# A change to a kernel

A Trainium2 kernel in raw Bass for eight cores. Each change is traced through the code before it is run; then its result is given, and at the end why.

## The reference

~~~python
import math
import jax, jax.numpy as jnp
from jax import lax
import numpy as np
D_MODEL = 2048
BATCH = 4
SEQ = 2048
DEPTH = 1
D_MIX = D_MODEL
ATTN_WIDTH = D_MIX // 2
GMLP_WIDTH = D_MIX - ATTN_WIDTH
ATTN_HEAD_DIM = 128
N_ATTN_HEADS = ATTN_WIDTH // ATTN_HEAD_DIM
DIFF_HALF = ATTN_HEAD_DIM // 2
ROPE_DIM = DIFF_HALF // 4
ROPE_THETA = 500000.0
N_GMLP_HEADS = 8
GMLP_HEAD_DIM = GMLP_WIDTH // N_GMLP_HEADS
CHUNK = 128
Q_BLOCK = 128
QK_WIDTH = N_ATTN_HEADS * 2 * DIFF_HALF
IN_WIDTH = 2 * QK_WIDTH + ATTN_WIDTH + 2 * GMLP_WIDTH
D_FF = 5632
CONV_WIDTH = 3
PLE_DIM = 256
EPS = 1e-6
kernel_name = "hybrid_diffattn_gmlp_convffn_encoder"
def rms_norm(x, g):
    xf = x.astype(jnp.float32)
    y = xf * lax.rsqrt(jnp.mean(xf * xf, axis=-1, keepdims=True) + EPS)
    return (y * g.astype(jnp.float32)).astype(x.dtype)
def layer_norm(x, g, b):
    xf = x.astype(jnp.float32)
    mu = jnp.mean(xf, axis=-1, keepdims=True)
    var = jnp.mean(jnp.square(xf - mu), axis=-1, keepdims=True)
    y = (xf - mu) * lax.rsqrt(var + EPS)
    return (y * g.astype(jnp.float32) + b.astype(jnp.float32)).astype(x.dtype)
def rope_tables(positions, dtype):
    inv_freq = ROPE_THETA ** (-jnp.arange(0, ROPE_DIM, 2, dtype=jnp.float32) / ROPE_DIM)
    ang = positions.astype(jnp.float32)[..., None] * inv_freq
    cos = jnp.cos(ang)[:, :, None, None, :].astype(dtype)
    sin = jnp.sin(ang)[:, :, None, None, :].astype(dtype)
    return cos, sin
def apply_partial_rope(t, cos, sin):
    half = ROPE_DIM // 2
    r1 = t[..., :half]
    r2 = t[..., half:ROPE_DIM]
    rotated = jnp.concatenate([r1 * cos - r2 * sin, r2 * cos + r1 * sin], axis=-1)
    return jnp.concatenate([rotated, t[..., ROPE_DIM:]], axis=-1)
def diff_attention(q, k, v, lam, lambda_init, g_subln):
    B, S = q.shape[0], q.shape[1]
    nb = S // Q_BLOCK
    scale = DIFF_HALF ** -0.5
    qb = q.reshape(B, nb, Q_BLOCK, N_ATTN_HEADS, 2, DIFF_HALF).transpose(1, 0, 2, 3, 4, 5)
    def block(qi):
        s = jnp.einsum('bqhcd,bkhcd->bhcqk', qi, k).astype(jnp.float32) * scale
        pr = jax.nn.softmax(s, axis=-1)
        a = pr[:, :, 0] - lam * pr[:, :, 1]
        return jnp.einsum('bhqk,bkhd->bqhd', a.astype(v.dtype), v)
    o = lax.map(block, qb)
    o = o.transpose(1, 0, 2, 3, 4).reshape(B, S, N_ATTN_HEADS, ATTN_HEAD_DIM)
    o = rms_norm(o, g_subln) * (1.0 - lambda_init)
    return o.reshape(B, S, ATTN_WIDTH)
def spatial_gating(u, v, ln_g, ln_b, w_s, b_s):
    B, S = u.shape[0], u.shape[1]
    u = jax.nn.gelu(u, approximate=False)
    v = layer_norm(jax.nn.gelu(v, approximate=False), ln_g, ln_b)
    vc = v.reshape(B, S // CHUNK, CHUNK, N_GMLP_HEADS, GMLP_HEAD_DIM)
    mixed = jnp.einsum('hpq,bcqhd->bcphd', w_s, vc) + b_s.T[None, None, :, :, None]
    return u * mixed.reshape(B, S, GMLP_WIDTH)
def conv_glu_ffn(x, w_up, conv_w, conv_b, w_down):
    h = x @ w_up
    hp = jnp.pad(h, ((0, 0), (1, 1), (0, 0)))
    h = hp[:, :-2] * conv_w[0] + hp[:, 1:-1] * conv_w[1] + hp[:, 2:] * conv_w[2] + conv_b
    g, u = jnp.split(h, 2, axis=-1)
    return (jax.nn.silu(g) * u) @ w_down
def setup_inputs(seed: int = 0) -> dict:
    key = jax.random.key(seed)
    ks = jax.random.split(key, 24)
    f32 = jnp.float32
    nrm = lambda k, shape, s: jax.random.normal(k, shape, f32) * s
    gain = lambda k, shape: 1.0 + 0.05 * jax.random.normal(k, shape, f32)
    L = DEPTH
    x = jax.random.normal(ks[0], (BATCH, SEQ, D_MODEL), f32)
    p = jax.random.normal(ks[1], (DEPTH, BATCH, SEQ, PLE_DIM), f32)
    positions = jnp.broadcast_to(jnp.arange(SEQ, dtype=jnp.int32), (BATCH, SEQ))
    return {
        "x": x,
        "p": p,
        "positions": positions,
        "g_mix": gain(ks[2], (L, D_MODEL)),
        "w_in": nrm(ks[3], (L, D_MODEL, IN_WIDTH), D_MODEL ** -0.5),
        "lambda_q1": nrm(ks[4], (L, DIFF_HALF), 0.1),
        "lambda_k1": nrm(ks[5], (L, DIFF_HALF), 0.1),
        "lambda_q2": nrm(ks[6], (L, DIFF_HALF), 0.1),
        "lambda_k2": nrm(ks[7], (L, DIFF_HALF), 0.1),
        "g_subln": gain(ks[8], (L, ATTN_HEAD_DIM)),
        "gmlp_ln_g": gain(ks[9], (L, GMLP_WIDTH)),
        "gmlp_ln_b": nrm(ks[10], (L, GMLP_WIDTH), 0.02),
        "w_spatial": nrm(ks[11], (L, N_GMLP_HEADS, CHUNK, CHUNK), CHUNK ** -0.5),
        "b_spatial": gain(ks[12], (L, N_GMLP_HEADS, CHUNK)),
        "w_out": nrm(ks[13], (L, D_MIX, D_MODEL), D_MIX ** -0.5),
        "g_ffn": gain(ks[14], (L, D_MODEL)),
        "w_up": nrm(ks[15], (L, D_MODEL, 2 * D_FF), D_MODEL ** -0.5),
        "conv_w": nrm(ks[16], (L, CONV_WIDTH, 2 * D_FF), CONV_WIDTH ** -0.5),
        "conv_b": nrm(ks[17], (L, 2 * D_FF), 0.02),
        "w_down": nrm(ks[18], (L, D_FF, D_MODEL), D_FF ** -0.5),
        "g_ple": gain(ks[19], (L, D_MODEL)),
        "w_ple_gate": nrm(ks[20], (L, D_MODEL, D_MODEL), D_MODEL ** -0.5),
        "w_ple_up": nrm(ks[21], (L, PLE_DIM, D_MODEL), PLE_DIM ** -0.5),
        "g_final": gain(ks[22], (D_MODEL,)),
    }
def reference(x, p, positions, g_mix, w_in, lambda_q1, lambda_k1, lambda_q2, lambda_k2,
              g_subln, gmlp_ln_g, gmlp_ln_b, w_spatial, b_spatial, w_out, g_ffn,
              w_up, conv_w, conv_b, w_down, g_ple, w_ple_gate, w_ple_up, g_final):
    B, S = x.shape[0], x.shape[1]
    cos, sin = rope_tables(positions, x.dtype)
    h = x
    for i in range(DEPTH):
        a = rms_norm(h, g_mix[i])
        z = a @ w_in[i]
        o0, o1, o2, o3 = QK_WIDTH, 2 * QK_WIDTH, 2 * QK_WIDTH + ATTN_WIDTH, 2 * QK_WIDTH + ATTN_WIDTH + GMLP_WIDTH
        q = z[..., :o0].reshape(B, S, N_ATTN_HEADS, 2, DIFF_HALF)
        k = z[..., o0:o1].reshape(B, S, N_ATTN_HEADS, 2, DIFF_HALF)
        v = z[..., o1:o2].reshape(B, S, N_ATTN_HEADS, ATTN_HEAD_DIM)
        gu = z[..., o2:o3]
        gv = z[..., o3:]
        q = apply_partial_rope(q, cos, sin)
        k = apply_partial_rope(k, cos, sin)
        lambda_init = 0.8 - 0.6 * math.exp(-0.3 * i)
        lam = (jnp.exp(jnp.sum(lambda_q1[i].astype(jnp.float32) * lambda_k1[i].astype(jnp.float32)))
               - jnp.exp(jnp.sum(lambda_q2[i].astype(jnp.float32) * lambda_k2[i].astype(jnp.float32)))
               + lambda_init)
        attn_out = diff_attention(q, k, v, lam, lambda_init, g_subln[i])
        gmlp_out = spatial_gating(gu, gv, gmlp_ln_g[i], gmlp_ln_b[i],
                                  w_spatial[i], b_spatial[i])
        mix = jnp.concatenate([attn_out, gmlp_out], axis=-1)
        h = h + mix @ w_out[i]
        h = h + conv_glu_ffn(rms_norm(h, g_ffn[i]), w_up[i], conv_w[i], conv_b[i], w_down[i])
        gate = jax.nn.sigmoid(rms_norm(h, g_ple[i]) @ w_ple_gate[i])
        h = h + (p[i] @ w_ple_up[i]) * gate
    return rms_norm(h, g_final)
~~~

## The kernel

This version passes the check below. Parts that the changes do not touch are left out, as marked.

~~~python
import itertools
import math
import types
from contextlib import ExitStack
import numpy as np
import concourse.bass as bass
import concourse.mybir as mybir
from concourse.bass_utils import run_bass_kernel_spmd
F32 = mybir.dt.float32
BF16 = mybir.dt.bfloat16
I32 = mybir.dt.int32
AF = mybir.ActivationFunctionType
ALU = mybir.AluOpType
AX = mybir.AxisListType
D = 2048
S = 2048
NOWN = 1024
# ... lines 18 to 31 left out
class Reg:
    __slots__ = ("w", "r", "name")
    def __init__(self, name=""):
        self.w = None
        self.r = {}
        self.name = name
class DSem:
    def __init__(self, sem):
        self.sem = sem
        self.cnt = 0
class Eng:
    def __init__(self, name):
        self.name = name
        self.items = []
        self.sem = None
        self.cnt = 0
# ... lines 48 to 50 left out
class Plan:
# ... lines 52 to 57 left out
    def new_dsem(self):
        d = DSem(self.newsem())
        self.dsems.append(d)
        return d
    def _waits(self, e, reads, writes):
        deps = {}
        def add(tok):
            if tok is None:
                return
            sem, val = tok
            k = id(sem)
            if k in deps:
                if deps[k][1] < val:
                    deps[k] = (sem, val)
            else:
                deps[k] = (sem, val)
# ... lines 74 to 80 left out
        for k, (sem, val) in deps.items():
# ... lines 82 to 86 left out
            waits.append((sem, val))
# ... lines 88 to 97 left out
    def op(self, en, fn, reads=(), writes=(), inc=True):
        e = self.E[en]
        if e.sem is None or (e.cnt >= EPOCH and not e.pending):
            e.sem = self.newsem()
            e.owned.add(id(e.sem))
            e.cnt = 0
        waits = self._waits(e, reads, writes)
        tok = (e.sem, e.cnt + 1)
        e.items.append((waits, _freeze(fn), ("inc", e.sem) if inc else None))
# ... lines 107 to 112 left out
    def dma(self, en, fn, dsem, reads=(), writes=(), after=()):
        e = self.E[en]
        waits = self._waits(e, reads, list(writes) + list(after))
        dsem.cnt += 16
        tok = (dsem.sem, dsem.cnt)
        e.items.append((waits, _freeze(fn), ("dma", dsem.sem)))
        self._mark(tok, reads, writes)
    def inherit(self, new, olds):
        for o in olds:
            for tok in ([o.w] if o.w else []) + list(o.r.values()):
                k = id(tok[0])
                if k not in new.r or new.r[k][1] < tok[1]:
                    new.r[k] = tok
    def barrier(self, engines=("pe", "act", "dve", "pool", "sp")):
        toks = []
        for n, e in self.E.items():
            assert not e.pending
            if e.sem is not None and e.cnt > 0:
                toks.append((e.sem, e.cnt))
        for d in self.dsems:
            if d.cnt > 0:
                toks.append((d.sem, d.cnt))
        for n in engines:
            e = self.E[n]
            waits = []
            for sem, val in toks:
                k = id(sem)
# ... lines 140 to 144 left out
                waits.append((sem, val))
            if waits:
                e.items.append((waits, None, None))
    def replay(self, en, eng):
        for waits, fn, post in self.E[en].items:
            for sem, val in waits:
                eng.wait_ge(sem, val)
# ... lines 152 to 154 left out
            if post is not None:
                ins.then_inc(post[1], 1 if post[0] == "inc" else 16)
GROUPS = (15, 15, 14)
NB = 342
BLK = ((0, 342), (342, 342), (684, 342))
NT = 1026
def build_nc():
# ... lines 162 to 169 stand in the diff
    gcols_d = din("gcols", [128, 4, 16])
    lncols_d = din("lncols", [128, 2, 8])
    gsub_d = din("gsub", [128, 1])
    lamv_d = din("lamv", [128, 4, 64])
    wsT_d = din("wsT", [128, 8, 128])
    bsb_d = din("bsb", [128, 8, 128])
    cw_d = din("cw", [128, 88, 4])
    wq_d = din("wq", [8, 128, 2048])
    wk_d = din("wk", [8, 128, 2048])
    wv_d = din("wv", [2, 4, 128, 2048])
    wu_d = din("wu", [8, 128, 2048])
    wgv_d = din("wgv", [2, 4, 128, 2048])
# ... lines 182 to 188 left out
    with ExitStack() as es:
        big = es.enter_context(nc.sbuf_tensor("big", [128, TOTAL], F32))
        ps = es.enter_context(nc.psum_tensor("ps", [128, 8, 512], F32))
        sems = [es.enter_context(nc.semaphore("s%d" % i)) for i in range(100)]
        P = Plan(sems)
# ... lines 194 to 199 left out
        def V(o, dt, *dims):
            n = 1
            for d_ in dims:
                n *= d_
            assert o % 4 == 0
            if dt == F32 or dt == I32:
                ap = big[:, o // 4:o // 4 + n]
                if dt == I32:
                    ap = ap.bitcast(I32)
            else:
                ap = big[:, o // 4:o // 4 + (n + 1) // 2].bitcast(BF16)
                if n % 2:
                    ap = ap[:, 0:n]
            if len(dims) == 2:
                ap = ap.rearrange("p (a b) -> p a b", a=dims[0])
            elif len(dims) == 3:
                ap = ap.rearrange("p (a b c) -> p a b c", a=dims[0], b=dims[1])
            return ap
# ... lines 218 to 223 left out
        NW = 6
        ZW = carve(NW * 4096)
        ZT = carve(2 * 4128)
        ZR = carve(4128)
        ZRO = carve(4128)
# ... lines 229 to 234 left out
        lncols = V(carve(64), F32, 2, 8)
        gsubc = V(carve(32), F32, 8)[:, 0:1]
        lams = V(carve(32), F32, 8)
        neglam = lams[:, 4:5]
        wsTb = V(carve(2048), BF16, 8, 128)
# ... lines 240 to 245 left out
        xga = V(Z1, BF16, 16, 1152)
        xgb = V(Z2, BF16, 16, 1024)
        kT = V(Z3, BF16, 8, 2048)
# ... lines 249 to 252 left out
        mixG = uT
        XS = [V(Z4 + i * 4096, F32, 1024) for i in range(4)]
        SQ = [V(Z6 + i * 4096, F32, 1024) for i in range(2)]
        ACC = [V(Z6 + 8192 + i * 4096, F32, 1024) for i in range(2)]
        TC = V(ZT, F32, 1032)
        TS = V(ZT + 4128, F32, 1032)
        rown = V(ZR, F32, 1032)
        roth = V(ZRO, F32, 1024)
        KS = [V(ZS + i * 2080, BF16, 1040) for i in range(3)]
        RT = [V(Z5 + i * 4096, F32, 1024) for i in range(4)]
        gel = V(Z2, BF16, 9, 1024)
        biash = V(Z2 + 18432, F32, 8, 128)
        ut = [V(Z2 + 22528 + i * 4128, F32, 1032) for i in range(2)]
        to = Z5 + 16384
        posi = V(to, I32, 16)
        posf = V(to + 64, F32, 16)
        invf = V(to + 128, F32, 8)
        lamv = V(to + 160, F32, 4, 64)
# ... lines 271 to 287 left out
        Rb = [Reg("bank%d" % i) for i in range(8)]
# ... lines 289 to 296 left out
        def pe(out, lhsT, rhs, start, stop, reads, writes, inc):
            P.op("pe", lambda e: e.matmul(out, lhsT=lhsT, rhs=rhs, start=start, stop=stop), reads=reads, writes=writes, inc=inc)
        def act(out, in_, func, reads, writes, **kw):
            P.op("act", lambda e: e.activation(out=out, in_=in_, func=func, **kw), reads=reads, writes=writes)
        def tt(out, a, b, op, reads, writes, en="dve"):
            P.op(en, lambda e: e.tensor_tensor(out=out, in0=a, in1=b, op=op), reads=reads, writes=writes)
        def stt(out, a, sc, b, op0, op1, reads, writes):
            P.op("dve", lambda e: e.scalar_tensor_tensor(out=out, in0=a, scalar=sc, in1=b, op0=op0, op1=op1), reads=reads, writes=writes)
        def tsc(out, a, s1, s2, op0, op1, reads, writes, en="dve"):
            if s2 is None:
                P.op(en, lambda e: e.tensor_scalar(out=out, in0=a, scalar1=s1, scalar2=None, op0=op0), reads=reads, writes=writes)
            else:
                P.op(en, lambda e: e.tensor_scalar(out=out, in0=a, scalar1=s1, scalar2=s2, op0=op0, op1=op1), reads=reads, writes=writes)
# ... lines 310 to 321 stand in the diff
        gr = []
        a0_ = 0
        for n_ in GROUPS:
            gr.append((a0_, n_))
            a0_ += n_
        ffn_order = []
        for gi, (p0, npr) in enumerate(gr):
# ... lines 329 to 332 left out
        for kind, gi, p in ffn_order:
            if kind == "up":
                WU += [wup_d[p], wup_d[44 + p]]
            else:
                p0, npr = gr[gi]
                WU += [wdn_d[j, :, p0:p0 + npr, :] for j in range(16)]
        WU += [wg_d[t] for t in range(16)]
        class Slot:
            def __init__(self, o):
                self.o = o
                self.reg = Reg("w")
                self.ds = P.new_dsem()
        wfree = [Slot(ZW + i * 4096) for i in range(NW)]
# ... lines 346 to 358 stand in the diff
            assert len(got) == n
            wuse[0] += n
            return got
        def release(sls):
            for sl in sls:
                wfree.append(sl)
            pump()
# ... lines 366 to 374 left out
        cr = {}
        def cload(nm, dst, src, en="sp", after=()):
            cr[nm] = Reg(nm)
            P.dma(en, lambda e: e.dma_start(out=dst, in_=src), P.new_dsem(), writes=[cr[nm]], after=after)
        cload("gcols", gcols, gcols_d)
        DS_x = [P.new_dsem() for _ in range(4)]
        x_i = [0]
        sq_i = [0]
        R_XS = [Reg() for _ in range(4)]
        R_SQ = [Reg() for _ in range(2)]
# ... lines 385 to 396 stand in the diff
            if i == 0:
                act(ACC[a], XS[s], AF.Square, [R_XS[s]], [R_ACC[a]])
            else:
                q = sq_i[0] % 2
                sq_i[0] += 1
                act(SQ[q], XS[s], AF.Square, [R_XS[s]], [R_SQ[q]])
                tt(ACC[a], ACC[a], SQ[q], ALU.add, [R_SQ[q]], [R_ACC[a]])
# ... lines 404 to 413 stand in the diff
            sq_i[0] += 1
            act(SQ[q], XS[s], AF.Square, [R_XS[s]], [R_SQ[q]])
            dst = ACC[a][:, i * 128:i * 128 + 128]
            P.op("dve", lambda e: e.tensor_reduce(out=dst, in_=SQ[q].rearrange("p (k n) -> p n k", k=8), axis=AX.X, op=ALU.add),
                 reads=[R_SQ[q]], writes=[R_ACC[a]])
            if i == 1:
                tt(ACC[a][:, 0:128], ACC[a][:, 0:128], ACC[a][:, 128:256], ALU.add, [], [R_ACC[a]])
# ... lines 421 to 425 left out
        def rstd_bcast(acc, R_acc, n, dst, R_dst, b, scale=1.0 / D):
            pe(ps[:, b, 0:n], onesf, acc, True, True, [R_acc, R_c], [Rb[b]], True)
            tsc(dst, ps[:, b, 0:n], scale, EPS, ALU.mult, ALU.add, [Rb[b]], [R_dst])
            lnexp(dst, R_dst)
        def rstd_tok(acc, R_acc, ntile, t0, R_dst, b):
            for t in range(ntile):
                pe(ps[:, b, t:t + 1], acc[:, t * 128:(t + 1) * 128], onesf[:, 0:1], True, True, [R_acc, R_c], [Rb[b]], t == ntile - 1)
            dst = rtok[:, t0:t0 + ntile]
            tsc(dst, ps[:, b, 0:ntile], 1.0 / D, EPS, ALU.mult, ALU.add, [Rb[b]], [R_dst])
            lnexp(dst, R_dst)
        R_ang = Reg("ang")
        R_lam = Reg("lam")
        def angles():
# ... lines 439 to 462 left out
        def rope_tables(t0, n, col0, rstd, R_r, R_t):
            for tab, (src, dst) in enumerate(((cosT, TC), (sinT, TS))):
                b = 6 + tab
                for i in range((n + 127) // 128):
                    r = rep_i[0] % 2
                    rep_i[0] += 1
                    m = min(128, n - i * 128)
                    cpy(rep[r], src[:, t0 + i, :].unsqueeze(1).broadcast_to([128, 16, 8]), [R_ang], [R_rep[r]])
                    pe(ps[:, b, i * 128:i * 128 + m], rep[r].rearrange("p a b -> p (a b)"), identf[:, 0:m], True, True,
                       [R_rep[r], R_c], [Rb[b]], True)
                tt(dst[:, col0:col0 + n], ps[:, b, 0:n], rstd, ALU.mult, [Rb[b], R_r], [R_t])
        ks_i = [0]
        R_KS = [Reg() for _ in range(3)]
        DS_k = [P.new_dsem() for _ in range(3)]
# ... lines 477 to 480 left out
        def move(s, pieces, n, dstT, R_list, col, after):
            rg = Reg()
            for d0, hh, s0, m in pieces:
                P.dma("sp", lambda e: e.dma_start(out=dstT[d0:d0 + m, hh, col:col + n], in_=KS[s][s0:s0 + m, 0:n]), DS_k[s],
                      reads=[R_KS[s]], after=after)
                R_list[hh].append(rg)
            rg.w = (DS_k[s].sem, DS_k[s].cnt)
        def rope_pieces(which):
            return [(64 * (ch % 2) + 48 + 8 * which, ch // 2, ch * 8, 8) for ch in range(16)]
        def rest_pieces(j):
            out = []
            for ch in range(16):
                a0, a1 = max(128 * j, 48 * ch), min(128 * j + 128, 48 * ch + 48)
# ... lines 494 to 500 stand in the diff
            sl = {}
            def mm(t, bi):
                if t not in sl:
                    (sl[t],) = take()
                wt = V(sl[t].o, BF16, 16, 128)
                x0, m = blocks[bi]
                b = banksets[t % len(banksets)][bi]
                for kc in range(16):
                    pe(ps[:, b, 0:m], wt[:, kc, :], xg[:, kc, x0:x0 + m], kc == 0, kc == 15, [sl[t].reg] + xr(x0, m, kc), [Rb[b]], kc == 15)
# ... lines 510 to 514 left out
            def epi(t):
                if t == 0:
                    return
                if t == 1:
                    s1, s2 = kslot(), kslot()
                    p1, r1 = span(0)
                    p2, r2 = span(1)
                    cs, sn = TC[:, 0:n], TS[:, 0:n]
                    tt(v3(rt[0]), p1, v3(cs), ALU.mult, r1 + R_t, [R_rt[0]])
                    tt(v3(rt[1]), p1, v3(sn), ALU.mult, r1 + R_t, [R_rt[1]])
                    tt(v3(rt[2]), p2, v3(sn), ALU.mult, r2 + R_t, [R_rt[2]])
                    tt(v3(rt[3]), p2, v3(cs), ALU.mult, r2 + R_t, [R_rt[3]])
                    tt(KS[s1][:, 0:n], rt[0][:, 0:n], rt[2][:, 0:n], ALU.subtract, [R_rt[0], R_rt[2]], [R_KS[s1]])
                    move(s1, rope_pieces(0), n, dstT, R_list, col, after)
                    tt(KS[s2][:, 0:n], rt[3][:, 0:n], rt[1][:, 0:n], ALU.add, [R_rt[3], R_rt[1]], [R_KS[s2]])
                    move(s2, rope_pieces(1), n, dstT, R_list, col, after)
                    return
                s = kslot()
# ... lines 533 to 553 stand in the diff
            ws = [V(sl.o, BF16, 4, 512) for sl in sls]
            for t in tiles:
                b = bankset[vb_i[0] % len(bankset)]
                vb_i[0] += 1
                for kc in range(16):
                    pe(ps[:, b, :], xg[:, kc, t * 128:(t + 1) * 128], ws[kc // 4][:, kc % 4, :], kc == 0, kc == 15,
                       [sls[kc // 4].reg] + xr(t * 128, 128, kc), [Rb[b]], kc == 15)
                    if t == tiles[-1] and kc % 4 == 3:
                        release([sls[kc // 4]])
                epi(t, b)
                if hook is not None:
                    hook()
        R_V = [[Reg() for _ in range(2)] for _ in range(16)]
        R_rtok = [Reg() for _ in range(5)]
        def v_epi(hf_, t0, en):
            def epi(t, b):
                T = t0 + t
                dst = Vt[:, T, hf_ * 512:(hf_ + 1) * 512]
                if en == "act":
                    act(dst, ps[:, b, :], AF.Copy, [Rb[b], R_rtok[T // 4]], [R_V[T][hf_]], scale=rtok[:, T:T + 1])
                else:
                    tsc(dst, ps[:, b, :], rtok[:, T:T + 1], None, ALU.mult, None, [Rb[b], R_rtok[T // 4]], [R_V[T][hf_]])
            return epi
# ... lines 577 to 579 left out
            return f
        xrb, xra = xr_of(R_xgb), xr_of(R_xga)
        R_roth = [Reg(), Reg()]
        R_rown = [Reg(), Reg(), Reg()]
        R_tco = [Reg(), Reg()]
        R_tca = [Reg(), Reg(), Reg()]
        R_kT = [[[] for _ in range(8)] for _ in range(2)]
# ... lines 587 to 615 stand in the diff
        own_work.append(lambda: own_rstd(1))
        own_work.append(lambda: own_rstd(2))
        def own_rstd(bk):
            a = (0, 1, 0)[bk]
            n, nt = (512, 512, 2)[bk], (4, 4, 1)[bk]
            dst = rown[:, bk * 512:bk * 512 + n]
            rstd_bcast(ACC[a][:, 0:n], R_ACC[a], n, dst, R_rown[bk], 4)
            rstd_tok(ACC[a][:, 0:nt * 128], R_ACC[a], nt, 4 * bk if bk < 2 else 16, R_rtok[bk] if bk < 2 else R_rtok[4], 5)
# ... lines 624 to 640 stand in the diff
        cload("lncols", lncols, lncols_d)
# ... lines 642 to 656 stand in the diff
            for k in range(4):
                hh = 4 * i + k
                stt(biash[:, hh, :], ps[:, 4 + i, k * 128:(k + 1) * 128], lncols[:, 1, hh:hh + 1], biash[:, hh, :], ALU.mult, ALU.add,
                    [Rb[4 + i], cr["lncols"]], [R_bias])
        R_gel = [Reg() for _ in range(9)]
        R_bn = Reg("bn")
        bnst = V(ZRO, F32, 9, 2, 6)
# ... lines 664 to 668 left out
        def gv_epi(hf_):
            def epi(t, b):
                dst = gel[:, t, hf_ * 512:(hf_ + 1) * 512]
                ridx = t // 4
                T = t if t < 8 else 16
                act(dst, ps[:, b, :], AF.Gelu, [Rb[b], R_rtok[ridx if t < 8 else 4]], [R_gel[t]], scale=rtok[:, T:T + 1])
                P.op("dve", lambda e: e.bn_stats(out=bnst[:, t, hf_, :], in_=dst), reads=[R_gel[t]], writes=[R_bn])
# ... lines 676 to 683 stand in the diff
        R_u = [Reg() for _ in range(8)]
        for r in R_u:
            P.inherit(r, R_SQ + R_ACC)
# ... lines 687 to 693 stand in the diff
            for bi, (x0, m) in enumerate(BLK):
                for kc in range(16):
                    pe(ps[:, bs[bi], 0:m], wt[:, kc, :], xga[:, kc, x0:x0 + m], kc == 0, kc == 15, [sl.reg] + xra(x0, m, kc), [Rb[bs[bi]]],
                       kc == 15)
            release([sl])
# ... lines 699 to 704 stand in the diff
        vn_work = list(range(9))
        def vn_hook():
            for t in vn_work[:2]:
                P.op("dve", lambda e: e.tensor_scalar(out=gel[:, t, :], in0=gel[:, t, :], scalar1=bnmv[:, t, 0:1], scalar2=mr[:, t:t + 1],
                                                      op0=ALU.subtract, op1=ALU.mult), reads=[R_bn], writes=[R_gel[t]])
            del vn_work[:2]
        RQ = [ut[0], ut[1], V(ZRO + 640, F32, 342), V(ZRO + 640 + 1376, F32, 342)]
# ... lines 712 to 717 stand in the diff
            wt = V(sl0[t].o, BF16, 16, 128)
            bs = TB[t % 2]
            for bi, (x0, m) in enumerate(BLK):
                for kc in range(16):
                    pe(ps[:, bs[bi], 0:m], wt[:, kc, :], xga[:, kc, x0:x0 + m], kc == 0, kc == 15, [sl0[t].reg] + xra(x0, m, kc),
                       [Rb[bs[bi]]], kc == 15)
            release([sl0[t]])
# ... lines 725 to 731 left out
        for bi, (x0, m) in enumerate(BLK):
            for which, (tab, base, s, op) in enumerate(((TS, 0, s1, ALU.subtract), (TC, 1, s2, ALU.add))):
                tmp, R_tmp = RQ[2 + which], R_RQ[2 + which]
# ... lines 735 to 737 left out
                else:
                    tt(KS[s][:, x0:x0 + m], tmp, ut[1][:, x0:x0 + m], ALU.add, [R_ut[1], R_tmp], [R_KS[s]])
        move(s1, rope_pieces(0), NT, qT, R_qm, 0, R_XS)
        move(s2, rope_pieces(1), NT, qT, R_qm, 0, R_XS)
        for t in range(2, 8):
            q_mm(t)
            s = kslot()
# ... lines 745 to 768 stand in the diff
        hx = ut[0][:, 0:16].rearrange("p (a b) -> p a b", a=8)
        tt(hx, ps[:, 6, 0:16].rearrange("p (a b) -> p a b", a=8), lncols[:, 0, :].unsqueeze(2).broadcast_to([128, 8, 2]), ALU.mult,
           [Rb[6], cr["lncols"]], [R_ut[0]])
        tt(hx, hx, biash[:, :, 0:2], ALU.add, [R_bias], [R_ut[0]])
        tt(mixG[:, :, 1024:1026], mixG[:, :, 1024:1026], hx, ALU.mult, [R_ut[0]], R_u)
# ... lines 774 to 784 stand in the diff
        R_XO = [Reg(), Reg()]
        for r in R_XO:
            P.inherit(r, R_KS)
        R_ss, R_r0, R_r1, R_q2, R_hsq = [Reg() for _ in range(5)]
# ... lines 789 to 795 stand in the diff
            P.inherit(r, oldh)
        units = [(b, hh) for b in range(3) for hh in range(8)]
        LAG = 3
        def emit_qk(k):
            (b, hh), kt = units[k // 16], k % 16
            s = k % 2
            rq = R_qm[hh] + (R_kT[0][hh] if kt < 8 else R_kT[1][hh]) if kt in (0, 8) else []
# ... lines 803 to 834 left out
        def post_b(u):
            b, hh = units[u]
# ... lines 837 to 842 left out
        def wout_gen(b, ob, late=None):
            for j in range(16):
                (sl,) = take()
                wt = V(sl.o, BF16, 16, 128)
                bk = ob[j % len(ob)]
                for kc in range(16):
                    src = mixA if kc < 8 else mixG
# ... lines 850 to 913 left out
        for _ in wout_gen(2, [0, 1, 2, 3, 4, 5], late):
            pass
        R_rf = Reg("rffn")
        def ffn_rstd():
            P.inherit(R_rf, [R_q2, R_hsq])
            for b in range(3):
                acc, Ra = (hacc[:, b * NB:(b + 1) * NB], R_hacc[b]) if b < 2 else (hacc2, R_r1)
                bk = 6 + b % 2
# ... lines 922 to 1030 left out
        for j in range(16):
# ... lines 1032 to 1046 left out
            t_, R_t = gt[s], R_gt[s]
# ... lines 1048 to 1055 left out
        for j in range(16):
            hd = h[:, j, 0:1024]
            tt(hd, hd, rffn[:, 0:1024], ALU.mult, [R_rf], [R_h[j][0]], "pool" if j % 3 == 2 else "dve")
            P.dma("sp", lambda e: e.dma_start(out=y_d[j], in_=hd), P.new_dsem(), reads=[R_h[j][0]])
        assert wuse[0] == len(WU) and wnext[0] == len(WU), (wuse[0], wnext[0], len(WU))
        P.barrier()
        for n_, e_ in P.E.items():
            assert not e_.pending, n_
        with nc.Block() as block:
            @block.tensor
            def _(eng):
                P.replay("pe", eng)
            @block.scalar
            def _(eng):
                P.replay("act", eng)
            @block.vector
            def _(eng):
                P.replay("dve", eng)
            @block.gpsimd
            def _(eng):
                P.replay("pool", eng)
            @block.sync
            def _(eng):
                P.replay("sp", eng)
    return nc
def make_in_maps(inp):
    x = np.asarray(inp["x"], np.float32)
    p = np.asarray(inp["p"], np.float32)[0]
    pos = np.asarray(inp["positions"], np.int32)
    sq = lambda k: np.ascontiguousarray(np.asarray(inp[k], np.float32)[0])
    ca = np.ascontiguousarray
# ... lines 1087 to 1091 left out
    lncols = ca(np.stack([cols(sq("gmlp_ln_g")), cols(sq("gmlp_ln_b"))], axis=1))
    gsub = ca(sq("g_subln").reshape(128, 1))
    lamv = rep(np.stack([sq("lambda_q1"), sq("lambda_k1"), sq("lambda_q2"), sq("lambda_k2")]))
    invf = rep((500000.0 ** (-np.arange(0, 16, 2, dtype=np.float32) / 16)).astype(np.float32))
# ... lines 1096 to 1103 left out
    wq, wk = ftiles(w_in[:, 0:1024][:, perm]), ftiles(w_in[:, 1024:2048][:, perm])
    wv, wu, wgv = ttiles(w_in[:, 2048:3072]), ftiles(w_in[:, 3072:4096]), ttiles(w_in[:, 4096:5120])
    wo, wup, wg = ftiles(w_out), ftiles(w_up), ftiles(w_gate)
    wdn = ca(w_down.reshape(44, 128, 16, 128).transpose(2, 1, 0, 3))
    wpu = ca(w_pleup.reshape(2, 128, D).transpose(1, 0, 2))
    ws = sq("w_spatial")
# ... lines 1110 to 1115 stand in the diff
        b, hf = c // 2, c % 2
        if hf == 0:
            xl, pl, posl, wsl, bsl, taps = x[b], p[b, :NOWN], pos[b], ws, bs, (0, 1, 2)
        else:
            xl, pl, posl = x[b, ::-1], p[b, ::-1][:NOWN], pos[b, ::-1]
# ... lines 1121 to 1127 stand in the diff
            "wq": wq, "wk": wk, "wv": wv, "wu": wu, "wgv": wgv, "wo": wo, "wup": wup, "wdn": wdn, "wg": wg, "wpu": wpu,
        })
    return maps
def assemble(results):
    out = np.empty((4, S, D), np.float32)
    for c in range(8):
        b, hf = c // 2, c % 2
# ... lines 1135 to 1145 left out
~~~

## The check

Each version is built for the chip and then run in the instruction-level simulator with its race detector on. The run must end, and the outputs must be finite and agree with the reference within bounds. A version can fail by a data race, a semaphore race, a deadlock, NaN or inf, wrong values, a read of memory that it has not written, or a refusal by the build. The simulator fills memory that was never written with NaN and refuses most reads of bytes that still belong to an earlier tile.

## Change 1, to the kernel above

~~~diff
--- before.py
+++ after.py
@@ -162,8 +162,9 @@
     nc = bass.Bass("TRN2", target_bir_lowering=False, dynamic_dma_scratch_size=4096)
     def din(name, shape, dt=F32):
         return nc.dram_tensor(name, list(shape), dt, kind="ExternalInput").ap()
-    xo_d = din("xo", [128, 16, 1024])
-    xa_d = din("xa", [128, 16, 1152])
+    xo_d = din("xo", [2, 8, 128, 1024])
+    xa_d = din("xa", [2, 8, 128, 1024])
+    xh_d = din("xh", [2, 128, 1024])
     pT_d = din("pT", [128, 2, NOWN])
     pos_d = din("pos", [128, 16], I32)
     invf_d = din("invf", [128, 8])
@@ -310,12 +311,11 @@
         def cpy(out, a, reads, writes, en="dve"):
             P.op(en, lambda e: e.tensor_copy(out=out, in_=a), reads=reads, writes=writes)
         WU = []
-        WU += [wk_d[t] for t in range(8)]
-        WU += [wv_d[hf_, u] for hf_ in range(2) for u in range(4)]
-        WU += [wk_d[t] for t in range(8)]
-        WU += [wv_d[hf_, u] for hf_ in range(2) for u in range(4)]
-        WU += [wgv_d[hf_, u] for hf_ in range(2) for u in range(4)]
-        WU += [wu_d[t] for t in range(8)]
+        def four(w, a, b):
+            return [w[a, u] for u in range(4)] if b is None else [w[t] for t in range(a, b)]
+        WU += four(wk_d, 0, 4) + four(wv_d, 0, None) + four(wk_d, 4, 8) + four(wv_d, 1, None)
+        WU += four(wk_d, 0, 4) + four(wv_d, 0, None) + four(wk_d, 4, 8) + four(wv_d, 1, None)
+        WU += four(wu_d, 0, 4) + four(wgv_d, 0, None) + four(wu_d, 4, 8) + four(wgv_d, 1, None)
         WU += [wq_d[t] for t in range(8)]
         for _ in range(3):
             WU += [wo_d[t] for t in range(16)]
@@ -346,13 +346,13 @@
         wlive = []
         wnext = [0]
         wuse = [0]
-        def pump():
-            while wfree and wnext[0] < len(WU):
+        def pump(limit=1000, reads=()):
+            while wfree and wnext[0] < min(limit, len(WU)):
                 sl = wfree.pop(0)
                 src = WU[wnext[0]]
                 wnext[0] += 1
                 dst = V(sl.o, BF16, 2048) if len(src.shape) == 2 else V(sl.o, BF16, src.shape[1], 128)
-                P.dma("pool", lambda e: e.dma_start(out=dst, in_=src), sl.ds, writes=[sl.reg])
+                P.dma("pool", lambda e: e.dma_start(out=dst, in_=src), sl.ds, reads=reads, writes=[sl.reg])
                 wlive.append(sl)
         def take(n=1):
             got = wlive[wuse[0]:wuse[0] + n]
@@ -385,12 +385,16 @@
         R_ACC = [Reg(), Reg()]
         R_xgb = [[Reg() for _ in range(16)] for _ in range(2)]
         R_xga = [[Reg() for _ in range(16)] for _ in range(3)]
-        def load_piece(xd, c0, dst, R_dst, a, i):
+        x_q = []
+        def x_issue(src):
             s = x_i[0] % 4
             x_i[0] += 1
+            P.dma("sp", lambda e: e.dma_start(out=XS[s], in_=src), DS_x[s], writes=[R_XS[s]])
+            x_q.append(s)
+        def load_piece(c0, dst, R_dst, a, i):
+            s = x_q.pop(0)
             k0, k1 = 2 * i, 2 * i + 1
             xs = XS[s].rearrange("p (a b) -> p a b", a=2)
-            P.dma("sp", lambda e: e.dma_start(out=xs, in_=xd[:, k0:k0 + 2, c0:c0 + 512]), DS_x[s], writes=[R_XS[s]])
             act(dst[:, k0, c0:c0 + 512], xs[:, 0, :], AF.Copy, [R_XS[s], cr["gcols"]], [R_dst[i]], scale=gcols[:, 0, k0:k0 + 1])
             tsc(dst[:, k1, c0:c0 + 512], xs[:, 1, :], gcols[:, 0, k1:k1 + 1], None, ALU.mult, None, [R_XS[s], cr["gcols"]],
                 [R_dst[8 + i]])
@@ -404,10 +408,8 @@
             if i == 7:
                 tt(ACC[a][:, 0:512], ACC[a][:, 0:512], ACC[a][:, 512:1024], ALU.add, [], [R_ACC[a]])
         def load_halo(a, i):
-            s = x_i[0] % 4
-            x_i[0] += 1
+            s = x_q.pop(0)
             xs = XS[s].rearrange("p (a b) -> p a b", a=8)
-            P.dma("sp", lambda e: e.dma_start(out=xs, in_=xa_d[:, 8 * i:8 * i + 8, 1024:1152]), DS_x[s], writes=[R_XS[s]])
             tt(xga[:, 8 * i:8 * i + 8, 1024:1152], xs, gcols[:, 0, 8 * i:8 * i + 8].unsqueeze(2).broadcast_to([128, 8, 128]), ALU.mult,
                [R_XS[s], cr["gcols"]], [R_xga[2][0]])
             q = sq_i[0] % 2
@@ -494,7 +496,7 @@
                 if a0 < a1:
                     out.append((64 * (ch % 2) + a0 - 48 * ch, ch // 2, a0 - 128 * j, a1 - a0))
             return out
-        def qk_proj(xg, xr, blocks, rstd, R_r, R_t, dstT, R_list, col, banksets, rt, R_rt, after, first=1, hook=None, mid=None):
+        def qk_proj(xg, xr, blocks, rstd, R_r, R_t, dstT, R_list, col, banksets, rt, R_rt, after):
             n = sum(m for _, m in blocks)
             w = blocks[0][1]
             nb = len(blocks)
@@ -533,21 +535,15 @@
                 p1, r1 = span(t)
                 tt(v3(KS[s]), p1, v3(rstd), ALU.mult, r1 + R_r, [R_KS[s]])
                 move(s, rest_pieces(t - 2), n, dstT, R_list, col, after)
-            for bi in range(nb):
-                for t in range(first):
-                    mm(t, bi)
-            if mid is not None:
-                mid()
-            for t in range(first):
-                release([sl[t]])
-                epi(t)
-            for t in range(first, 8):
+            def tile(t):
                 for bi in range(nb):
                     mm(t, bi)
                 release([sl[t]])
                 epi(t)
-                if hook is not None:
-                    hook()
+            def done(t):
+                release([sl[t]])
+                epi(t)
+            return mm, done, tile
         vb_i = [0]
         def tok_proj(xg, xr, tiles, epi, bankset, hook=None):
             sls = take(4)
@@ -587,29 +583,56 @@
         R_qm = [[] for _ in range(8)]
         R_RT = [Reg() for _ in range(4)]
         DB = [(0, 1), (2, 3), (4, 5)]
-        pump()
+        own_src = [xa_d[bk, i] for bk in range(2) for i in range(8)] + [xh_d[i] for i in range(2)]
+        pump(2)
+        for i in range(3):
+            x_issue(xo_d[0, i])
+        cload("pos", posi, pos_d)
+        cload("invf", invf, invf_d)
+        cload("lamv", lamv, lamv_d)
+        cload("gsub", gsubc, gsub_d)
+        oth_src = [xo_d[bk, i] for bk in range(2) for i in range(8)][3:] + own_src
+        angles()
+        def next_x():
+            if oth_src:
+                x_issue(oth_src.pop(0))
+        def rt_bcast_o(bk):
+            rstd_bcast(ACC[bk][:, 0:512], R_ACC[bk], 512, roth[:, bk * 512:(bk + 1) * 512], R_roth[bk], 6)
+            rstd_tok(ACC[bk][:, 0:512], R_ACC[bk], 4, 8 + 4 * bk, R_rtok[2 + bk], 7)
+        def tables_o(bk):
+            rope_tables(8 + 4 * bk, 512, bk * 512, roth[:, bk * 512:(bk + 1) * 512], R_roth[bk], R_tco[bk])
+        mm, done, tile = qk_proj(xgb, xrb, [(0, 512), (512, 512)], roth, R_roth, R_tco, kT, R_kT[1], 1024, DB, RT, R_RT, [])
         for i in range(8):
-            load_piece(xo_d, 0, xgb, R_xgb[0], 0, i)
-            if i == 1:
-                cload("pos", posi, pos_d)
-                cload("invf", invf, invf_d)
-                cload("lamv", lamv, lamv_d)
-                cload("gsub", gsubc, gsub_d)
-        for i in range(8):
-            load_piece(xo_d, 512, xgb, R_xgb[1], 1, i)
-        angles()
-        def oth_mid():
-            for bk in range(2):
-                dst = roth[:, bk * 512:(bk + 1) * 512]
-                rstd_bcast(ACC[bk][:, 0:512], R_ACC[bk], 512, dst, R_roth[bk], 6 + bk)
-            for bk in range(2):
-                rope_tables(8 + 4 * bk, 512, bk * 512, roth[:, bk * 512:(bk + 1) * 512], R_roth[bk], R_tco[bk])
-            for bk in range(2):
-                rstd_tok(ACC[bk][:, 0:512], R_ACC[bk], 4, 8 + 4 * bk, R_rtok[2 + bk], 6 + bk)
+            next_x()
+            load_piece(0, xgb, R_xgb[0], 0, i)
+            if i == 3:
+                pump(3, reads=[R_xgb[0][3]])
+            if i == 6:
+                pump(4, reads=[R_xgb[0][6]])
+        for t in range(3):
+            mm(t, 0)
+        for i in range(4):
+            next_x()
+            load_piece(512, xgb, R_xgb[1], 1, i)
+        rt_bcast_o(0)
+        pump(6, reads=[R_xgb[1][2]])
+        for i in range(4, 8):
+            if i < 7:
+                next_x()
+            load_piece(512, xgb, R_xgb[1], 1, i)
+        tables_o(0)
+        mm(0, 1)
+        mm(1, 1)
+        rt_bcast_o(1)
+        tables_o(1)
+        done(0)
+        done(1)
+        mm(2, 1)
+        done(2)
         own_work = []
         for bk in range(2):
             for i in range(8):
-                own_work.append(lambda bk=bk, i=i: load_piece(xa_d, bk * 512, xga, R_xga[bk], bk, i))
+                own_work.append(lambda bk=bk, i=i: load_piece(bk * 512, xga, R_xga[bk], bk, i))
         own_work.append(lambda: load_halo(0, 0))
         own_work.insert(16, lambda: own_rstd(0))
         own_work.append(lambda: load_halo(0, 1))
@@ -624,17 +647,25 @@
         def own_hook():
             if own_work:
                 own_work.pop(0)()
-        qk_proj(xgb, xrb, [(0, 512), (512, 512)], roth, R_roth, R_tco, kT, R_kT[1], 1024, DB, RT, R_RT, [], first=3, hook=own_hook,
-                mid=oth_mid)
-        for r in R_tca:
-            P.inherit(r, R_tco)
+                next_x()
+        for _ in range(3):
+            next_x()
+        tile(3)
+        own_hook()
+        P.inherit(R_tca[0], R_tco)
+        P.inherit(R_tca[1], R_tco)
+        P.inherit(R_tca[2], R_tco)
         early = [R_ang, R_lam]
         for hf_ in range(2):
             for t in range(8):
                 P.inherit(R_V[8 + t][hf_], early)
-            tok_proj(xgb, xrb, range(8), v_epi(hf_, 8, "act"), [0, 1, 2, 3], hook=own_hook)
+        tok_proj(xgb, xrb, range(8), v_epi(0, 8, "act"), [6, 7], hook=own_hook)
+        for t in range(4, 8):
+            tile(t)
+            own_hook()
+        tok_proj(xgb, xrb, range(8), v_epi(1, 8, "act"), [6, 7], hook=own_hook)
         while own_work:
-            own_work.pop(0)()
+            own_hook()
         R_bias = Reg("bias")
         oldb = R_xgb[0] + R_xgb[1]
         P.inherit(R_bias, oldb)
@@ -642,15 +673,24 @@
         cload("cw", cw, cw_d)
         cload("wsT", wsTb, wsT_d, "pool")
         P.dma("sp", lambda e: e.dma_start(out=biash, in_=bsb_d), P.new_dsem(), writes=[R_bias])
-        def own_mid():
-            for bk in range(3):
-                n = (512, 512, 2)[bk]
-                rope_tables((0, 4, 8)[bk], n, bk * 512, rown[:, bk * 512:bk * 512 + n], R_rown[bk], R_tca[bk])
-        qk_proj(xga, xra, [(0, 512), (512, 512)], rown, R_rown, R_tca, kT, R_kT[0], 0, DB, RT, R_RT, [], first=2, mid=own_mid)
+        mm, done, tile = qk_proj(xga, xra, [(0, 512), (512, 512)], rown, R_rown, R_tca, kT, R_kT[0], 0, DB, RT, R_RT, [])
+        for t in range(2):
+            mm(t, 0)
+            mm(t, 1)
+        for bk in range(3):
+            n = (512, 512, 2)[bk]
+            rope_tables((0, 4, 8)[bk], n, bk * 512, rown[:, bk * 512:bk * 512 + n], R_rown[bk], R_tca[bk])
+        done(0)
+        done(1)
+        tile(2)
+        tile(3)
         for hf_ in range(2):
             for t in range(8):
                 P.inherit(R_V[t][hf_], R_RT)
-            tok_proj(xga, xra, range(8), v_epi(hf_, 0, "act"), [0, 1, 2, 3])
+        tok_proj(xga, xra, range(8), v_epi(0, 0, "act"), [6, 7])
+        for t in range(4, 8):
+            tile(t)
+        tok_proj(xga, xra, range(8), v_epi(1, 0, "act"), [6, 7])
         for i in range(2):
             pe(ps[:, 4 + i, :], onesb, wsTb[:, 4 * i:4 * i + 4, :].rearrange("p a b -> p (a b)"), True, True, [R_c, cr["wsT"]],
                [Rb[4 + i]], True)
@@ -676,8 +716,6 @@
                 if hf_ == 1:
                     P.op("dve", lambda e: e.bn_aggr(out=bnmv[:, t, :], in_=bnst[:, t, :, :].rearrange("p a b -> p (a b)")), writes=[R_bn])
             return epi
-        for hf_ in range(2):
-            tok_proj(xga, xra, range(9), gv_epi(hf_), [6, 7, 0, 1, 2, 3])
         R_ut = [Reg(), Reg()]
         for r in R_ut:
             P.inherit(r, oldb)
@@ -687,7 +725,7 @@
         TB = [(0, 1, 2), (3, 4, 5)]
         def b3(ap, m=NB):
             return ap[:, 0:3 * m].rearrange("p (a b) -> p a b", a=3)
-        for t in range(8):
+        def gu_tile(t):
             (sl,) = take()
             wt = V(sl.o, BF16, 16, 128)
             bs = TB[t % 2]
@@ -699,6 +737,10 @@
             u = t % 2
             tt(b3(ut[u]), ps[:, bs[0]:bs[0] + 3, 0:NB], b3(rown), ALU.mult, [Rb[i] for i in bs] + R_rown, [R_ut[u]])
             act(uT[:, t, 0:NT], ut[u][:, 0:NT], AF.Gelu, [R_ut[u]], [R_u[t]])
+        for hf_ in range(2):
+            for t in range(4):
+                gu_tile(4 * hf_ + t)
+            tok_proj(xga, xra, range(9), gv_epi(hf_), [6, 7])
         tsc(mr, bnmv[:, :, 1], EPS, None, ALU.add, None, [], [R_bn])
         lnexp(mr, R_bn)
         R_RQ = [R_ut[0], R_ut[1], Reg(), Reg()]
@@ -712,6 +754,24 @@
         for r in (R_RQ[2], R_RQ[3]):
             P.inherit(r, R_roth)
         R_qb = [[Reg() for _ in range(3)] for _ in range(8)]
+        sp_i = [0]
+        def spatial():
+            if sp_i[0] >= 16:
+                return
+            grp, hh = sp_i[0] // 8, sp_i[0] % 8
+            b = (6, 7)[sp_i[0] % 2]
+            sx, R_sx = SPT[sp_i[0] % 2], R_SPT[sp_i[0] % 2]
+            sp_i[0] += 1
+            for k in range(4):
+                t = 4 * grp + k
+                pe(ps[:, b, k * 128:(k + 1) * 128], gel[:, t, hh * 128:(hh + 1) * 128], wsTb[:, hh, :], True, True,
+                   [R_gel[t], cr["wsT"]], [Rb[b]], k == 3)
+            stt(sx.rearrange("p (a b) -> p a b", a=4), ps[:, b, :].rearrange("p (a b) -> p a b", a=4), lncols[:, 0, hh:hh + 1],
+                biash[:, hh, :].unsqueeze(1).broadcast_to([128, 4, 128]), ALU.mult, ALU.add, [Rb[b], R_bias, cr["lncols"]], [R_sx])
+            dst = mixG[:, hh, grp * 512:(grp + 1) * 512]
+            tt(dst, dst, sx, ALU.mult, [R_sx], [R_u[hh]])
+        SPT = [V(ZRO, F32, 512), V(ZRO + 2048, F32, 512)]
+        R_SPT = [Reg(), Reg()]
         sl0 = {}
         def q_mm(t):
             (sl0[t],) = take()
@@ -745,24 +805,16 @@
             bs = TB[t % 2]
             tt(b3(KS[s]), ps[:, bs[0]:bs[0] + 3, 0:NB], b3(rown), ALU.mult, [Rb[i] for i in bs] + R_rown, [R_KS[s]])
             move(s, rest_pieces(t - 2), NT, qT, R_qm, 0, R_XS)
-            vn_hook()
-        while vn_work:
-            vn_hook()
-        sb_i = [0]
-        for grp in range(2):
-            for hh in range(8):
-                b = (6, 7)[sb_i[0] % 2]
-                u = sb_i[0] % 2
-                sb_i[0] += 1
-                for k in range(4):
-                    t = 4 * grp + k
-                    pe(ps[:, b, k * 128:(k + 1) * 128], gel[:, t, hh * 128:(hh + 1) * 128], wsTb[:, hh, :], True, True,
-                       [R_gel[t], cr["wsT"]], [Rb[b]], k == 3)
-                tmp = ut[u][:, 0:512].rearrange("p (a b) -> p a b", a=4)
-                stt(tmp, ps[:, b, :].rearrange("p (a b) -> p a b", a=4), lncols[:, 0, hh:hh + 1],
-                    biash[:, hh, :].unsqueeze(1).broadcast_to([128, 4, 128]), ALU.mult, ALU.add, [Rb[b], R_bias, cr["lncols"]], [R_ut[u]])
-                dst = mixG[:, hh, grp * 512:(grp + 1) * 512]
-                tt(dst, dst, ut[u][:, 0:512], ALU.mult, [R_ut[u]], [R_u[hh]])
+            if t == 2:
+                while vn_work:
+                    vn_hook()
+                for r in R_SPT:
+                    P.inherit(r, [R_bn] + R_RQ[2:] + R_roth)
+            else:
+                for _ in range(3):
+                    spatial()
+        while sp_i[0] < 16:
+            spatial()
         for hh in range(8):
             pe(ps[:, 6, 2 * hh:2 * hh + 2], gel[:, 8, hh * 128:(hh + 1) * 128], wsTb[:, hh, 0:2], True, True, [R_gel[8], cr["wsT"]], [Rb[6]],
                hh == 7)
@@ -774,11 +826,17 @@
         R_h = [[Reg() for _ in range(3)] for _ in range(16)]
         DS_h = [P.new_dsem() for _ in range(4)]
         oldh = R_xga[0] + R_xga[1] + R_xga[2] + oldb + R_gel + R_ut + [R_bias]
-        for i in range(4):
-            P.dma("sp", lambda e: e.dma_start(out=h[:, 4 * i:4 * i + 4, :], in_=xa_d[:, 4 * i:4 * i + 4, 0:NT]), DS_h[i], after=oldh)
-            for j in range(4 * i, 4 * i + 4):
-                for b in range(3):
-                    R_h[j][b].w = (DS_h[i].sem, DS_h[i].cnt)
+        for bk in range(2):
+            for i in range(8):
+                src = xa_d[bk, i].rearrange("p (a b) -> p a b", a=2)
+                P.dma("sp", lambda e: e.dma_start(out=h[:, 2 * i:2 * i + 2, bk * 512:(bk + 1) * 512], in_=src), DS_h[bk], after=oldh)
+        for i in range(2):
+            src = xh_d[i].rearrange("p (a b) -> p a b", a=8)[:, :, 0:2]
+            P.dma("sp", lambda e: e.dma_start(out=h[:, 8 * i:8 * i + 8, 1024:1026], in_=src), DS_h[2], after=oldh)
+        for j in range(16):
+            R_h[j][0].w = (DS_h[0].sem, DS_h[0].cnt)
+            R_h[j][1].r = {0: (DS_h[0].sem, DS_h[0].cnt), 1: (DS_h[1].sem, DS_h[1].cnt)}
+            R_h[j][2].r = {1: (DS_h[1].sem, DS_h[1].cnt), 2: (DS_h[2].sem, DS_h[2].cnt)}
         R_P = [Reg() for _ in range(6)]
         for r in R_P:
             P.inherit(r, R_tca)
@@ -789,7 +847,7 @@
         for r in (R_ss, R_r0, R_r1):
             P.inherit(r, R_rown)
         for r in (R_q2, R_hsq):
-            P.inherit(r, [R_bn] + R_roth + R_RQ[2:])
+            P.inherit(r, [R_bn] + R_roth + R_RQ[2:] + R_SPT)
         hacc = V(ZE, F32, 684)
         R_hacc = [Reg(), Reg()]
         for r in R_hacc:
@@ -1110,6 +1168,10 @@
     bs = sq("b_spatial")
     cwv = sq("conv_w")
     cbv = sq("conv_b")
+    def xpieces(t, n):
+        k = 1024 // n
+        f = t.T.reshape(16 // k, k, 128, t.shape[0] // n, n)
+        return ca(f.transpose(3, 0, 2, 1, 4).reshape(t.shape[0] // n, 16 // k, 128, 1024))
     fm = lambda t: ca(t.T.reshape(-1, 128, t.shape[0]).transpose(1, 0, 2))
     maps = []
     for c in range(8):
@@ -1121,7 +1183,7 @@
             wsl, bsl, taps = ws[:, ::-1, ::-1], bs[:, ::-1], (2, 1, 0)
         cw4 = np.stack([cwv[taps[0]], cwv[taps[1]], cwv[taps[2]], cbv], axis=-1)
         maps.append({
-            "xo": fm(xl[1024:]), "xa": fm(xl[:1152]), "pT": fm(pl),
+            "xo": xpieces(xl[1024:], 512), "xa": xpieces(xl[:1024], 512), "xh": xpieces(xl[1024:1152], 128)[0], "pT": fm(pl),
             "pos": ca(posl.reshape(16, 128).T.astype(np.int32)), "invf": invf,
             "gcols": gcols, "lncols": lncols, "gsub": gsub, "lamv": lamv,
             "wsT": ca(np.transpose(wsl, (2, 0, 1))), "bsb": rep(ca(bsl)), "cw": ca(cw4.reshape(88, 128, 4).transpose(1, 0, 2)),
~~~

### Trace

1. The diff in order.
 - Inputs: `xo`/`xa` become `[2, 8, 128, 1024]` pieces; `xh` `[2, 128, 1024]` is new.
 - `WU` is reordered in fours (wk, wv, wk, wv; then wu, wgv, wu, wgv).
 - `pump` gains `limit` and `reads`.
 - The x load splits into `x_issue` (DMA into `XS[s]`, `s` queued in `x_q`) and `load_piece`/`load_halo`, which pop `x_q`.
 - `qk_proj` returns `mm, done, tile`.
 - The other-half phase is hand-ordered over banks 0-7; `own_hook` also calls `next_x`, after three extra `next_x` calls.
 - `tok_proj` moves to banks 6, 7 between tiles 3 and 4.
 - `gu_tile` precedes each gv pass.
 - `spatial` uses `SPT` in `ZRO` instead of `ut`.
 - The `h` reload uses 18 DMAs on three `DS_h` semaphores.
 - `xpieces` is added on the host.

2. Host layout. For `xa`, n = 512 and k = 2: `t.T` is (2048, 1024), reshaped to (8, 2, 128, 2, 512), transposed to (2, 8, 128, 2, 512), then to (2, 8, 128, 1024). Piece (bk, i) holds chunks 2i and 2i+1 of column block bk, which is what `xs[:, 0, :]` and `xs[:, 1, :]` expect. For `xh`, k = 8: (2, 8, 128, 1, 128) becomes (1, 2, 128, 1024), and `[0]` gives (2, 128, 1024). `x_issue` copies [128, 1024] into an fp32 [128, 1024] view, so shapes match.

3. Weights. `pump(2)`, `pump(3)`, `pump(4)`, `pump(6)` leave four loads issued before `mm(0..2, 0)` takes three, and six afterwards. `done(0)`, `done(1)`, `done(2)` release three slots, `tile(3)` one more, so ten loads are issued when `tok_proj` does `take(4)` on entries 4 to 7, which are `wv_d[0]`. The next four entries are wk 4-7, then `wv_d[1]`. The take order follows `WU`, also for wu 0-3, wgv 0, wu 4-7, wgv 1. The assertion `len(got) == n` holds here.

4. The x queue. Can an issue reach a slot whose piece has not yet been consumed? There are four slots, `s = x_i[0] % 4`. Three pieces are issued at the start: 0, 1, 2 in slots 0, 1, 2. In the first loop, i = 0 issues piece 3 to slot 3 and consumes piece 0; i = 1 issues piece 4 to slot 0, after `load_piece` has recorded its reads of `R_XS[0]`. At i = 7 the issue is piece 10 to slot 2, and piece 7 is consumed. Three are pending after each trip, so this part is sound.

5. The second block. `range(4)` issues pieces 11 to 14 and consumes 8 to 11. `range(4, 8)` issues only for i = 4, 5, 6, that is pieces 15, 16, 17, and consumes 12 to 15. The count is 18 issued, 16 consumed, two pending: piece 16 = `xa_d[0, 0]` in slot 0 and piece 17 = `xa_d[0, 1]` in slot 1. `oth_src` includes `own_src`, so these issues are real.

6. Before `tile(3)` stands `for _ in range(3): next_x()`. It issues piece 18 to slot 2, 19 to slot 3 and 20 to 20 % 4 = slot 0. No `own_work` item has run yet; the first runs in the `own_hook()` after `tile(3)`. So five pieces are pending in four slots, and piece 20 = `xa_d[0, 4]` is issued over piece 16. Does a register stop it? `writes=[R_XS[0]]` can only wait on accesses already recorded, here piece 16's DMA. The reader of piece 16 is not yet in the plan, so nothing can wait for it.

7. What the first hook then reads: `load_piece(0, xga, R_xga[0], 0, 0)` pops slot 0 and waits for `R_XS[0].w`, now the token of piece 20 (DS_x[0] pieces 0, 4, 8, 12, 16, 20, so 96). The full 96 means piece 20's data has landed; the Trainium skill's DMA page says that a semaphore at its full increment marks all data landed. `xga` chunks 0 and 1 thus receive x chunks 8 and 9, scaled by `gcols` of chunks 0 and 1.

8. Does it correct itself? The hook then issues piece 21 to slot 1 while piece 17 still waits there. The second hook reads slot 1, now piece 21. A hook consumes one and issues one, so the excess stays: piece p is read as p + 4. In the middle, piece 20's turn reads piece 24 = `xa_d[1, 0]`, so column block 0 takes tokens of block 1. At the tail, piece 28 = `xa_d[1, 4]` reads piece 32, the halo. Only pieces 30 to 33, issued last in their slots, read their own data. `ACC`, and so `rown` and `rtok`, sum the same misplaced squares.

9. Could this be reported as a race? The overwriting DMA is issued against the recorded write of piece 16, and the read waits for the overwriting DMA. The lines of `_waits` that gather tokens for writes are left out, but the printed `add` takes (sem, val) tokens, and `R_XS` is the register that every XS access names. The bytes are written and finite, so no NaN arises.

10. Remaining places. `gu_tile` stands after `TB`, `R_u` and `R_ut` are set up, and the registers inherit `oldb` and `R_SQ + R_ACC`. `SPT` covers `ZRO` bytes 0 to 4096 of 4128; it inherits `R_bn`, `R_RQ[2:]` and `R_roth` after `vn_work` is emptied at t = 2, and the first `spatial` comes at t = 3. `R_q2` and `R_hsq` now inherit `R_SPT`.

11. The `h` reload. `DS_h[0]` and `DS_h[1]` collect 8 × 16 = 128 each and `DS_h[2]` 32; waits use those totals, so no partial count can satisfy them. Block 1 (columns 342-683) needs both halves, which its two `.r` tokens supply if the first access names the register under `writes`; the `wout_gen` lines that decide this are left out. `h` itself gets correct x, so the residual is right while the mixing branches are fed from misplaced chunks.

12. Ranking. The slot overrun of steps 6 to 8 is fixed by emission order and occurs on every schedule. It alters k, V, q, u and gv of the own half, and hence attention and gating outputs, by amounts of the order of the data. No printed line shows an earlier refusal, hang or unordered access. The forecast is a run that ends with finite outputs that disagree with the reference.

Verdict before the run: it gives wrong values (chance of passing: 4 in 100).

### Result

The version gave wrong values.

~~~text
output 0 (4, 2048, 2048): relative error 8.507e-01 (under 2e-2 is asked for); farthest at (2, 985, 1279): -3.219618797302246 for 1.830630898475647
~~~

## Trying a fix

Steps 6 to 8 found this fault. The relative error 8.507e-01 and the finite -3.219618797302246 for 1.830630898475647 at (2, 985, 1279) fit the own half fed from pieces four too late. A repair must keep at most four pieces pending: two stand before the prefetch loop, so two may join.

~~~diff
--- before.py
+++ after.py
@@ -649,5 +649,5 @@
                 own_work.pop(0)()
                 next_x()
-        for _ in range(3):
+        for _ in range(2):
             next_x()
         tile(3)
~~~

Pieces 18 and 19 fill slots 2 and 3. Each hook then consumes piece p before piece p + 4 is issued to the same slot, so the DMA waits for its readers. Pieces 20 to 33 are issued by the first fourteen hooks, before any own_rstd item. Every source is still issued, and weight counts are untouched. The risk left is a second value fault, for example in the h reload, hidden by the first. Chance of passing: 88 in 100.

The patched version passed the check.

The run confirms that with two prefetches instead of three the outputs meet the bounds; the patched version was not run on a chip. The patch cures the fault and gives up one early load; the rest of the change stands. `own_hook` still calls `next_x()` after items that consume no piece, such as `own_rstd(0)`. That is harmless only because the source list is empty by then; issuing only after a consume would mend it.

## Why change 1 failed

A dependency register orders a DMA only against accesses already planned, because the plan is made in emission order. `writes=[R_XS[s]]` therefore cannot hold a slot for a reader planned later. Before the change `load_piece` and `load_halo` issued the DMA and planned its readers in one call, so no slot was rotated onto while unread.

A chip would be harmed too, by the code: the wrong contents are fixed by the emitted order (not run).

The trace in hindsight. The deciding step is 6; steps 7 and 8 follow it into `xga`. Step 1 is loose, since only the first `tok_proj` pass of each half stands between tiles 3 and 4, and the second follows tile 7. "Only pieces 30 to 33" holds among the own-half pieces 16 to 33. Steps 9 and 11 rested partly on left-out lines, of `_waits` and `wout_gen`, and said so. The result settles that no race or refusal came first. The patched version keeps the weight order, the `SPT` buffers and the `h` reload unchanged, so the check raised no objection to them.

To carry over. When a load is split into an early issue and a later consume over rotating slots, count the issued but unread pieces just before every issue: dependency registers protect only readers already planned, so the count must be below the number of slots.
